# A change to a kernel

A Trainium2 kernel in raw Bass. Each change is traced through the code before it is run; then its result is given, and at the end why.

## The inputs

From the reference program:

~~~python
D_MODEL = 1024
BATCH = 1
SEQ = 256
DEPTH = 2
N_MIXERS = 2
EPS = 1e-6
ML_H = 4
ML_DV = 2 * D_MODEL // ML_H
ML_DQK = ML_DV // 2
ML_QK = ML_H * ML_DQK
ML_V = ML_H * ML_DV
ML_PROJ = 2 * ML_QK + 2 * ML_V + 2 * ML_H
ML_CHUNK = 64
CONV_K = 4
DA_DH = 64
DA_DV = 2 * DA_DH
DA_H = D_MODEL // DA_DV
DA_QK = DA_H * 2 * DA_DH
DA_PROJ = 2 * DA_QK + DA_H * DA_DV
DA_EPS = 1e-5
Q_BLOCK = 128
N_GROUPS = 4
EXPERTS_PER_GROUP = 8
N_EXPERTS = N_GROUPS * EXPERTS_PER_GROUP
TOP_K_IN_GROUP = 2
D_EXPERT = D_MODEL // 4
TOK_BLOCK = 128
kernel_name = 'hybrid_mlstm_diffattn_hmoe'
_drawn_inputs = setup_inputs
def setup_inputs(seed: int = 0) -> dict:
    key = jax.random.key(seed)
    ks = jax.random.split(key, 32)
    n_a = (DEPTH + 1) // 2
    n_b = DEPTH // 2
    D = D_MODEL
    def nrm(k, shape, scale):
        return jax.random.normal(k, shape, jnp.float32) * scale
    return {
        'x': nrm(ks[0], (BATCH, SEQ, D), 1.0),
        'norm_mix': 1.0 + nrm(ks[1], (DEPTH, D), 0.01),
        'norm_ffn': 1.0 + nrm(ks[2], (DEPTH, D), 0.01),
        'ml_w_in': nrm(ks[3], (n_a, D, ML_PROJ), D ** -0.5),
        'ml_conv': nrm(ks[4], (n_a, CONV_K, 2 * ML_QK), 0.5),
        'ml_b_i': nrm(ks[5], (n_a, ML_H), 0.1),
        'ml_b_f': jnp.linspace(3.0, 6.0, ML_H)[None, :] + nrm(ks[6], (n_a, ML_H), 0.01),
        'ml_norm': 1.0 + nrm(ks[7], (n_a, ML_V), 0.01),
        'ml_w_out': nrm(ks[8], (n_a, ML_V, D), ML_V ** -0.5),
        'da_w_in': nrm(ks[9], (n_b, D, DA_PROJ), D ** -0.5),
        'da_lq1': nrm(ks[10], (n_b, DA_DH), 0.1),
        'da_lk1': nrm(ks[11], (n_b, DA_DH), 0.1),
        'da_lq2': nrm(ks[12], (n_b, DA_DH), 0.1),
        'da_lk2': nrm(ks[13], (n_b, DA_DH), 0.1),
        'da_norm': 1.0 + nrm(ks[14], (n_b, DA_DV), 0.01),
        'da_w_out': nrm(ks[15], (n_b, DA_H * DA_DV, D), (DA_H * DA_DV) ** -0.5),
        'moe_w_group': nrm(ks[16], (DEPTH, D, N_GROUPS), D ** -0.5),
        'moe_b_group': nrm(ks[17], (DEPTH, N_GROUPS), 0.01),
        'moe_w_expert': nrm(ks[18], (DEPTH, D, N_EXPERTS), D ** -0.5),
        'moe_b_expert': nrm(ks[19], (DEPTH, N_EXPERTS), 0.01),
        'moe_w_gu': nrm(ks[20], (DEPTH, N_EXPERTS, D, 2 * D_EXPERT), D ** -0.5),
        'moe_w_down': nrm(ks[21], (DEPTH, N_EXPERTS, D_EXPERT, D), D_EXPERT ** -0.5),
        'final_norm': 1.0 + nrm(ks[22], (D,), 0.01),
    }
def setup_inputs(seed=0):
    import zlib
    import numpy as np
    out = dict(_drawn_inputs(seed))
    spreads = {}
    factors = {'ml_b_i': 64.0,
     'ml_norm': 12.755,
     'da_lq1': 6.59,
     'da_norm': 31.059,
     'moe_b_group': 26.403,
     'moe_b_expert': 10.792,
     'final_norm': 30.831,
     'norm_ffn': 6.371}
    for name, (base, spread) in spreads.items():
        noise = np.random.default_rng([zlib.crc32(name.encode()), seed]).standard_normal(out[name].shape)
        drawn = base * np.exp(spread * noise) if base else spread * noise
        out[name] = __import__('jax').numpy.asarray(drawn.astype(out[name].dtype))
    for name, factor in factors.items():
        out[name] = (out[name] * factor).astype(out[name].dtype)
    return out
~~~

## The kernel

This version passes the check below. Parts that the changes do not touch are left out, as marked.

~~~python
import math
from collections import deque
from contextlib import ExitStack
import concourse.bass as bass
from concourse import mybir
F32 = mybir.dt.float32
F32R = mybir.dt.float32r
BF16 = mybir.dt.bfloat16
I32 = mybir.dt.int32
U32 = mybir.dt.uint32
ALU = mybir.AluOpType
ACT = mybir.ActivationFunctionType
AX_X = mybir.AxisListType.X
P = 128
D = 1024
T = 256
NT = T // P
DC = D // P
EPS = 1e-6
HM = 4
DQK = 256
DV = 512
QC = 2 * HM * DQK // P
VM = HM * DV
VC = VM // P
TAPS = 4
HA = 8
DH = 64
DVA = 128
DA_EPS = 1e-5
G = 4
EG = 8
E = G * EG
F = D // 4
LOGITS = G + E
TOP = 8
LG_W = E + TOP
BIG = 1e30
# ... lines 39 to 47 stand in the diff
AFTER = (2, 4, 6, 7)
DA_BLOCKS = (0, 2, 1, 3, 4, 5)
QK_BANK = (0, 2, 4, 4)
SCORES_AT = (3, 8, 12, 16, 18, 21, 24, 26)
TURN_AT = (8, 12, 16, 18, 21, 24, 26, 29)
VALUES_AT = (25, 27, 28, 30)
VALUE_BANK = (7, 7, 7, 7, 7, 0, 1, 2)
AHEAD = 3
NPOS = 2 * T
W_TOP = 128
XS = NPOS + W_TOP
UE = 3
U_ML_IN = 24
U_ML_OUT = 8
U_MOE = UE * 44
U_DA_IN = 12
U_DA_OUT = 4
U0_ML_OUT = U_ML_IN
U0_MOE0 = U0_ML_OUT + U_ML_OUT
U0_DA_IN = U0_MOE0 + U_MOE
U0_DA_OUT = U0_DA_IN + U_DA_IN
U0_MOE1 = U0_DA_OUT + U_DA_OUT
U_ALL = U0_MOE1 + U_MOE
# ... lines 71 to 77 stand in the diff
N_OVER = 12
PART_W = 32
COL_RUNS = ((0, 0, N_RANK), (32, 0, N_WIDE), (64, 0, 1))
N_RANKED = sum(hi - lo for _, lo, hi in COL_RUNS)
C_RANKED = N_KEPT
C_OVER = C_RANKED + N_RANKED
N_COL = C_OVER + N_OVER
N_PICK = N_COL - N_KEPT
def ranked_column(base, rank):
    at = C_RANKED
    for b, lo, hi in COL_RUNS:
        if b == base and lo <= rank < hi:
            return at + rank - lo
        at += hi - lo
    raise ValueError((base, rank))
class Part:
    def __init__(self, slot, col, first):
        self.slot, self.col, self.first = slot, col, first
def slot_order():
    slots = [("kept", e) for e in range(N_KEPT)]
    over = 0
    for k, rank in enumerate(range(N_WIDE, N_RANK)):
        slots.append(("rank", rank))
        if k % 3 and over < N_OVER:
            slots.append(("over", over))
            over += 1
        if k % 5 == 1 and k < 15:
            slots.append(("rank", (1, 0, 2)[k // 5]))
    return slots
SLOTS = slot_order()
SLOT_COL = []
PARTS = []
LAST_PART = []
for _slot, (_kind, _k) in enumerate(SLOTS):
    if _kind == "kept":
        _own = [_k]
    elif _kind == "over":
        _own = [C_OVER + _k]
    else:
        _own = [ranked_column(_b, _k) for _b, _lo, _hi in COL_RUNS if _lo <= _k < _hi]
    SLOT_COL.append(_own[0])
    for _n, _col in enumerate(_own):
        PARTS.append(Part(_slot, _col, _n == 0))
    LAST_PART.append(len(PARTS) - 1)
N_SLOT = len(SLOTS)
UNITS_IN_ORDER = [(0, 0), (0, 1)]
for _slot in range(1, N_SLOT):
    UNITS_IN_ORDER += [(_slot, 0), (_slot, 1), (_slot - 1, 2)]
UNITS_IN_ORDER.append((N_SLOT - 1, 2))
UNIT_OF = {_own: _n for _n, _own in enumerate(UNITS_IN_ORDER)}
N_PART = len(PARTS)
COLS_MADE = 7 + P // PART_W * (2 + len(COL_RUNS)) + len(COL_RUNS)
OVER_PART = min(_n for _n, _part in enumerate(PARTS) if _part.col >= C_OVER)
def place_units():
    free = deque(range(RING))
    last = [None] * (RING + SPARE)
    places, prior = [], []
    for u in range(U_ALL):
        layer = 0 if u < U0_DA_IN else 1
        n = u - (U0_MOE0, U0_MOE1)[layer]
        if u in (U0_DA_IN, U0_DA_OUT):
            free = deque(p for p in free if p < RING)
        if 0 <= n < U_MOE and n in SPARE_AT[layer]:
# ... lines 141 to 147 stand in the diff
    return places, prior
PLACE, PRIOR = place_units()
NTH = [PLACE[:_u].count(_p) + 1 for _u, _p in enumerate(PLACE)]
RANK, CNT, CUM, LEFT, FROM, CAP, OVER, OVER_FROM, UNITS, BEFORE = range(1, 11)
C_CONV = 0
C_MLN = TAPS * QC
C_DAN = C_MLN + VC
N_COLS = C_DAN + 1
def program(nc, x, norm_mix, norm_ffn, ml_w_in, ml_conv, ml_b_i, ml_b_f, ml_norm, ml_w_out,
            da_w_in, da_lq1, da_lk1, da_lq2, da_lk2, da_norm, da_w_out,
            moe_w_group, moe_b_group, moe_w_expert, moe_b_expert, moe_w_gu, moe_w_down,
            final_norm, out):
    with ExitStack() as ctx:
        def sb(name, shape, dt=F32):
            return ctx.enter_context(nc.sbuf_tensor(name, shape, dt))
        def sem(name):
# ... lines 164 to 171 stand in the diff
        qkT = big[:, 0:QC * T].rearrange("p (c t) -> p c t", c=QC)
        v_sb = big[:, 4096:8192].rearrange("p (i v) -> p i v", i=NT)
        og = big[:, 8192:12288].rearrange("p (i v) -> p i v", i=NT)
        vA = big[:, 4096:6144].rearrange("p (i v) -> p i v", i=NT)
        Xs = big[:, 0:DC * XS].rearrange("p (c s) -> p c s", c=DC)
# ... lines 177 to 185 stand in the diff
        sT = wk[:, 1536:2304].rearrange("p (b n) -> p b n", b=2)
# ... lines 187 to 192 stand in the diff
        a_sb = wk[0:64, 768:1024].rearrange("p (b f) -> p b f", b=2)
        gr = wk[0:HM, 0:8 * T].rearrange("h (r t) -> h r t", t=T)
        hitT = sb("hitT", [P, 2, T], F32R)
        rel = sb("rel", [P, N_COL])
        rank_of = sb("rank_of", [E, N_RANKED])
        pick = sb("pick", [E, N_PICK])
        keys = wk[0:E, 1408:1440]
        keys_t = wk[0:E, 1440:1472]
        per_expert = sb("per_expert", [E, 16])
        kept_row = sb("kept_row", [E, E])
        kept_col = sb("kept_col", [E, 1])
        over_from = sb("over_from", [E, 8])
        over_no = sb("over_no", [E, N_OVER])
        col_cnt = sb("col_cnt", [P, N_COL])
        col_pos = sb("col_pos", [P, N_COL])
        first_at = sb("first_at", [1, N_COL], I32)
        expert_of = sb("expert_of", [1, N_COL], I32)
# ... lines 210 to 215 stand in the diff
        neg_ts = sb("neg_ts", [P, P])
        ident_b = sb("ident_b", [P, P], BF16)
        neg_qk = sb("neg_qk", [P, P], BF16)
        att_r = sb("att_r", [P, HA, 4])
        ones = sb("ones", [P, 1])
        ones_b = sb("ones_b", [P, P], BF16)
        earlier_b = sb("earlier_b", [P, P], BF16)
        earlier = sb("earlier", [E, E])
        expert_col = sb("expert_col", [E, 1])
        warm_in = sb("warm_in", [P, 1])
        warm_out = sb("warm_out", [P, 1])
        par_rows = sb("par_rows", [N_COLS, P])
        par = sb("par", [P, N_COLS])
        g_mix = sb("g_mix", [P, 2, DC])
        g_ffn = sb("g_ffn", [P, 2, DC])
        w_gate = sb("w_gate", [P, DC, 2 * HM])
        wg_h = wh[:, 2:4, :].rearrange("p b (k m) -> p (b k) m", m=P)
        wg_l = wl[:, 2:4, :].rearrange("p b (k m) -> p (b k) m", m=P)
        xnh = xTh[:, :, :].rearrange("p c t -> p (c t)").rearrange("p (i d) -> p i d", i=NT)
        xnl = xTl[:, :, :].rearrange("p c t -> p (c t)").rearrange("p (i d) -> p i d", i=NT)
        g_fin = big[:, SPARE_COL[0]:SPARE_COL[0] + D]
        hit = wh[:, 2:4, :]
        hit_1 = wl[:, 2:4, :]
        yh = wh[:, 0, :]
        yl = wl[:, 0, :]
        gT = wk[0:2 * HM, 2048:2048 + T]
        b_i = sb("b_i", [HM, 1])
        b_f = sb("b_f", [HM, 1])
        w_rout = sb("w_rout", [P, 2, DC, LOGITS])
        b_rout = sb("b_rout", [P, 2, NT, LOGITS])
        lam_s = sb("lam_s", [P, 8])
        st = sb("st", [P, 64])
        gc = sb("gc", [P, NT, 2 * HM])
        lg = sb("lg", [P, NT, LG_W])
        expert_no = sb("expert_no", [P, E])
        group_no = sb("group_no", [P, E])
        top = sb("top", [P, 2, NT, TOP])
        top_at = sb("top_at", [P, 2, NT, TOP], U32)
        rt = wk[:, 1024:1024 + 6 * NT * E].rearrange("p (n i e) -> p n i e", n=6, i=NT)
        asg = wk[:, 1472:1472 + NT * E // 2].bitcast(BF16).rearrange("p (i e) -> p i e", i=NT)
        zeros = sb("zeros", [P, E])
        rank_w = sb("rank_w", [P, E])
        ps = ctx.enter_context(nc.psum_tensor("ps", [P, 8, 512], F32))
        unit_loaded = [sem(f"unit_loaded{i}") for i in range(RING + SPARE)]
# ... lines 260 to 263 left out
        gu_mm = sem("gu_mm")
        sg_ready = sem("sg_ready")
        upper_copied = sem("upper_copied")
        pre_added = sem("pre_added")
        a_ready = sem("a_ready")
        a_T = sem("a_T")
        aT_ready = sem("aT_ready")
        y_mm = sem("y_mm")
        yh_made = sem("yh_made")
        yl_made = sem("yl_made")
        hitT_made = sem("hitT_made")
        put_mm = sem("put_mm")
        cnt_mm = sem("cnt_mm")
        pick_ready = sem("pick_ready")
        cols_mm = sem("cols_mm")
        experts_known = sem("experts_known")
        firsts_known = sem("firsts_known")
        units_known = sem("units_known")
        before_mm = sem("before_mm")
        over_picked = sem("over_picked")
        over_mm = sem("over_mm")
        over_known = sem("over_known")
        gates_known = sem("gates_known")
        pos_known = sem("pos_known")
        pos_mm = sem("pos_mm")
        wrow_mm = sem("wrow_mm")
        wrow_copied = sem("wrow_copied")
        small_split = sem("small_split")
        wg_zero = sem("wg_zero")
        xh_ready = sem("xh_ready")
        xl_ready = sem("xl_ready")
        gates_sel = sem("gates_sel")
        gates_copied = sem("gates_copied")
        pads_zero = sem("pads_zero")
        cols_made = sem("cols_made")
        asg_ready = sem("asg_ready")
# ... lines 300 to 305 stand in the diff
        g_mix_loaded = sem("g_mix_loaded")
        w_gate_loaded = sem("w_gate_loaded")
        conv_tap = sem("conv_tap")
        act_warm = sem("act_warm")
        warm_ready = sem("warm_ready")
        out_made = sem("out_made")
        res_T = sem("res_T")
        xrT_dve = sem("xrT_dve")
        xrT_act = sem("xrT_act")
        rms_ready = sem("rms_ready")
        xnh_ready = sem("xnh_ready")
        xnl_ready = sem("xnl_ready")
        par_loaded = sem("par_loaded")
        consts_loaded = sem("consts_loaded")
        tables_made = sem("tables_made")
        pool_step = sem("pool_step")
        par_T = sem("par_T")
        par_ready = sem("par_ready")
        act_step = sem("act_step")
        dve_step = sem("dve_step")
        squares = sem("squares")
        ms_ready = sem("ms_ready")
        root_ready = sem("root_ready")
        xn_ready = sem("xn_ready")
        xn_T = sem("xn_T")
        gates_mm = sem("gates_mm")
        gates_read = sem("gates_read")
        gate_exp = sem("gate_exp")
        gate_pre = sem("gate_pre")
        gate_rows = sem("gate_rows")
        gate_emt = sem("gate_emt")
        gate_cols_mm = sem("gate_cols_mm")
        gate_cols = sem("gate_cols")
        rows_bcast = sem("rows_bcast")
        conv_done = sem("conv_done")
        qk_ready = sem("qk_ready")
# ... lines 342 to 344 left out
        wt_ready = sem("wt_ready")
        s_ready = sem("s_ready")
        pv_mm = sem("pv_mm")
        hsq = sem("hsq")
        hms = sem("hms")
        hroot = sem("hroot")
        y_ready = sem("y_ready")
        y_T = sem("y_T")
        yh_ready = sem("yh_ready")
        yl_ready = sem("yl_ready")
        diag_ready = sem("diag_ready")
        res_done = sem("res_done")
        log_mm = sem("log_mm")
        gneg = sem("gneg")
        gsum = sem("gsum")
        ediff = sem("ediff")
        eexp = sem("eexp")
        lam_p = sem("lam_p")
        lam_e = sem("lam_e")
        asc_mm = sem("asc_mm")
        asc_max = sem("asc_max")
        aex = sem("aex")
        aw_ready = sem("aw_ready")
        aw_T = sem("aw_T")
        awT_ready = sem("awT_ready")
        apv = sem("apv")
        apv_read = sem("apv_read")
        att_sq = sem("att_sq")
        g_fin_loaded = sem("g_fin_loaded")
        out_ready = sem("out_ready")
        out_stored = sem("out_stored")
        wm_in = ml_w_in[0].rearrange("(p c) n -> p c n", c=DC)
        wd_in = da_w_in[0].rearrange("(p c) n -> p c n", c=DC)
        wm_out = ml_w_out[0].rearrange("(c p) n -> p c n", p=P)
        wd_out = da_w_out[0].rearrange("(c p) n -> p c n", p=P)
        def unit(u):
# ... lines 381 to 386 stand in the diff
        def unit_is_there(eng, u):
            eng.wait_ge(loaded(u), 16 * NTH[u])
# ... lines 389 to 395 stand in the diff
            else:
                sp.wait_ge(pv_mm, HM)
        def slot_free(sp, u):
            old = PRIOR[u]
            layer = 0 if u < U0_DA_IN else 1
            n = u - (U0_MOE0, U0_MOE1)[layer]
            if n in SPARE_AT[layer]:
                spare_free(sp, layer, SPARE_AT[layer].index(n))
            if old is None:
                return
            for stage, u0, n in MIX:
                if u0 <= old < u0 + n:
                    sp.wait_ge(l_made, 4 * (SPLIT0[stage] + old - u0 + 1))
                    return
            layer = 0 if old < U0_DA_IN else 1
            slot, k = UNITS_IN_ORDER[old - (U0_MOE0, U0_MOE1)[layer]]
            sp.wait_ge(gu_mm if k < 2 else y_mm, layer * N_PART + LAST_PART[slot] + 1)
        @block.sync
        def _(sp):
            def load(u, src, shape):
                slot_free(sp, u)
                dst = unit(u).rearrange("p (c n) -> p c n", c=shape)
                sp.dma_start(dst, src).then_inc(loaded(u), 16)
            def load_in(u0, w, blocks, u_block=0):
                for n, nb in enumerate(blocks):
                    for k in range(2):
                        load(u0 + 2 * (u_block + n) + k, w[:, 4 * k:4 * k + 4, nb * CH:(nb + 1) * CH], 4)
            def load_out(u0, w, units):
                for k in range(units):
                    load(u0 + k, w[:, 2 * k:2 * k + 2, :], 2)
            def moe(layer):
                gu = moe_w_gu[layer].rearrange("e (p c) f -> e p c f", c=DC)
                dn = moe_w_down[layer].rearrange("e (c p) n -> e p c n", c=2)
                u0 = (U0_MOE0, U0_MOE1)[layer]
                chosen = {}
                for n, (slot, j) in enumerate(UNITS_IN_ORDER):
# ... lines 432 to 437 left out
                    if j == 0:
                        if kind == "rank":
                            sp.wait_ge(experts_known, layer + 1)
                        else:
                            sp.wait_ge(over_known, layer + 1)
                        at = SLOT_COL[slot]
                        chosen[slot] = (sp.value_load(expert_of[0:1, at:at + 1], min_val=0, max_val=E - 1),
                                        sp.value_load(used[0:1, at:at + 1], min_val=0, max_val=1))
                    e, any_left = chosen[slot]
                    slot_free(sp, u)
                    src = gu[bass.ds(e, 1), :, 4 * j:4 * j + 4, :] if j < 2 else dn[bass.ds(e, 1), :, :, :]
                    sp.dma_start(unit(u).rearrange("p (c n) -> p c n", c=src.shape[2]),
                                 src.rearrange("e p c f -> p (e c) f"), cond=any_left).then_inc(loaded(u), 16)
            for i in range(NT):
                sp.dma_start(xres[:, i, :], x[0, i * P:(i + 1) * P, :]).then_inc(x_loaded, 16)
            sp.dma_start(g_mix[:], norm_mix.rearrange("l (p c) -> p l c", c=DC)).then_inc(g_mix_loaded, 16)
            sp.dma_start(w_gate[:], wm_in[:, :, U_ML_IN // 2 * 512:]).then_inc(w_gate_loaded, 16)
            load_in(0, wm_in, range(RING // 2))
            sp.dma_start(b_i[:], ml_b_i.rearrange("o h -> h o")).then_inc(consts_loaded, 16)
            sp.dma_start(b_f[:], ml_b_f.rearrange("o h -> h o")).then_inc(consts_loaded, 16)
            sp.dma_start(g_ffn[:], norm_ffn.rearrange("l (p c) -> p l c", c=DC)).then_inc(consts_loaded, 16)
            for layer in range(2):
                sp.dma_start(w_rout[:, layer, :, E:], moe_w_group[layer].rearrange("(p c) g -> p c g", c=DC)).then_inc(consts_loaded, 16)
                sp.dma_start(w_rout[:, layer, :, 0:E], moe_w_expert[layer].rearrange("(p c) g -> p c g", c=DC)).then_inc(consts_loaded, 16)
                for i in range(NT):
                    sp.dma_start(b_rout[:, layer, i, E:], moe_b_group[layer:layer + 1, :].to_broadcast([P, G])).then_inc(consts_loaded, 16)
                    sp.dma_start(b_rout[:, layer, i, 0:E], moe_b_expert[layer:layer + 1, :].to_broadcast([P, E])).then_inc(consts_loaded, 16)
            for n, src in enumerate((da_lq1, da_lk1, da_lq2, da_lk2)):
                sp.dma_start(lam_in[:, n, :], src.to_broadcast([P, DH])).then_inc(consts_loaded, 16)
            load_in(0, wm_in, range(RING // 2, U_ML_IN // 2), RING // 2)
# ... lines 468 to 472 left out
            last = max(u for u in range(U_ALL) if PLACE[u] == RING)
            slot, k = UNITS_IN_ORDER[last - U0_MOE1]
            sp.wait_ge(gu_mm if k < 2 else y_mm, N_PART + LAST_PART[slot] + 1)
            sp.dma_start(g_fin, final_norm.rearrange("(o d) -> o d", o=1).to_broadcast([P, D])).then_inc(g_fin_loaded, 16)
            for i in range(NT):
                sp.wait_ge(out_ready, i + 1)
                sp.dma_start(out[0, i * P:(i + 1) * P, :], xn[:, i, :]).then_inc(out_stored, 16)
            sp.wait_ge(out_stored, 16 * NT)
        @block.gpsimd
        def _(pool):
# ... lines 483 to 487 left out
            def done(ins):
                steps[0] += 1
                ins.then_inc(pool_step, 1)
                pool.wait_ge(pool_step, steps[0])
# ... lines 492 to 524 left out
            table(nc.gpsimd.memset(kept_row[:, 0:N_KEPT], float(KEPT_W)))
            table(nc.gpsimd.memset(kept_col[:], 0.0))
            table(nc.gpsimd.memset(kept_col[0:N_KEPT, :], float(KEPT_W)))
            table(nc.gpsimd.iota(over_from[:], [[32, 8]], base=0, channel_multiplier=0, allow_small_or_imprecise_dtypes=True))
            table(nc.gpsimd.iota(over_no[:], [[1, N_OVER]], base=0, channel_multiplier=0, allow_small_or_imprecise_dtypes=True))
            for p0 in range(0, P, PART_W):
                table(nc.gpsimd.iota(rel[p0:p0 + PART_W, 0:N_KEPT], [[0, N_KEPT]], base=1, channel_multiplier=1,
# ... lines 532 to 543 left out
            for layer in range(2):
# ... lines 545 to 549 left out
                nc.gpsimd.memset(Xs[:, :, NPOS:XS], 0.0).then_inc(pads_zero, 1)
                nc.gpsimd.memset(w_row[:, :, NPOS:XS], 0.0).then_inc(pads_zero, 1)
        @block.scalar
        def _(act):
# ... lines 554 to 571 left out
            def evac_T(n, g_col):
                for c in range(DC):
                    act.wait_ge(xn_T, 2 * n + c // 2 + 1)
                    nc.scalar.mul(xTh[:, c, :], ps[:, 4 + c // 2, c % 2 * T:(c % 2 + 1) * T], g_col[:, c:c + 1]).then_inc(xh_ready, 1)
# ... lines 576 to 583 left out
            def output(u0, ch0, chunks, T0, n, g_cols):
                def pair(b):
                    act.wait_ge(y_T, T0 // 2 + b + 1)
                    for c in (2 * b, 2 * b + 1):
                        nc.scalar.mul(xTh[:, c % DC, :], ps[:, 4 + b % 4, c % 2 * T:(c % 2 + 1) * T], g_cols(c)).then_inc(yh_ready, 1)
# ... lines 589 to 610 left out
            def ml_after(nb, k):
                c = 4 * nb + k
                if nb < 4:
# ... lines 614 to 617 left out
                    nc.scalar.mul(conv_u[:, c % 2, :], ps[:, c % 8, 0:T], w).then_inc(conv_tap, 1)
                if 0 < c <= QC:
                    act.wait_ge(conv_done, c)
                    nc.scalar.activation(qkT[:, c - 1, :], conv_u[:, (c - 1) % 2, :], ACT.Silu).then_inc(qk_ready, 1)
# ... lines 622 to 667 left out
            def experts(layer, first_two):
                n0 = layer * N_PART
                def window(n, at=None):
# ... lines 671 to 673 left out
                    if n == N_KEPT:
# ... lines 675 to 677 left out
                    if at is None:
                        at = act.value_load(first_at[0:1, part.col:part.col + 1], min_val=0, max_val=XS - PART_W)
                    nc.scalar.copy(xw[:, n % 2, :, :], Xs[:, :, bass.ds(at, PART_W)]).then_inc(xw_ready, 1)
# ... lines 681 to 702 left out
            def moe(layer):
                n = 2 * layer + 1
                warm(ACT.Sqrt)
                for i in range(NT):
# ... lines 707 to 713 left out
                    nc.scalar.mul(xnh[:, i, :], xres[:, i, :], st[:, 6 + i:7 + i]).then_inc(xnh_ready, 1)
# ... lines 715 to 723 left out
                first_two = [act.value_load(first_at[0:1, part.col:part.col + 1], min_val=0, max_val=XS - PART_W) for part in PARTS[0:2]]
                for c in range(0, DC, 2):
                    act.wait_ge(gath_mm, DC * layer + c + 1)
# ... lines 727 to 732 left out
            def da_after(nb, k):
                act.wait_ge(chunk_used, 4 * SPLIT0["da_in"] + 8 * (nb + 1))
                nc.scalar.copy(qkT[:, 4 * DA_BLOCKS[nb] + k, :], ps[:, QK_BANK[nb] + k // 2, k % 2 * T:(k % 2 + 1) * T]).then_inc(qk_ready, 1)
# ... lines 736 to 750 left out
            def head_squares(h):
# ... lines 752 to 754 left out
                for i in range(NT):
                    sq = nc.scalar.activation(conv_u[:, i, 0:DVA], og[:, i, h * DVA:(h + 1) * DVA], ACT.Square,
# ... lines 757 to 802 left out
        def _(dve):
            steps = [0]
            def done(ins):
                steps[0] += 1
                ins.then_inc(dve_step, 1)
                dve.wait_ge(dve_step, steps[0])
            def norm(n):
                for i in range(NT):
                    dve.wait_ge(squares, NT * n + i + 1)
                    nc.vector.tensor_scalar(st[:, 2 + i:3 + i], st[:, i:i + 1], 1.0 / D, EPS, ALU.mult, ALU.add).then_inc(ms_ready, 1)
# ... lines 813 to 820 left out
            def evac_T(n, g_col):
                for c in range(DC):
                    if c % 2 == 0:
                        dve.wait_ge(xh_ready, DC * (n // 2) + c + 2)
                    nc.vector.scalar_tensor_tensor(out=xTl[:, c, :], in0=ps[:, 4 + c // 2, c % 2 * T:(c % 2 + 1) * T],
# ... lines 826 to 834 left out
            def output(u0, ch0, chunks, T0, n, g_cols):
                def pair(b):
                    dve.wait_ge(yh_ready, T0 + 2 * b + 2)
                    for c in (2 * b, 2 * b + 1):
                        nc.vector.scalar_tensor_tensor(out=xTl[:, c % DC, :], in0=ps[:, 4 + b % 4, c % 2 * T:(c % 2 + 1) * T],
# ... lines 840 to 859 left out
            def low_rows(layer, i):
                dve.wait_ge(xnh_ready, NT * layer + i + 1)
                nc.vector.scalar_tensor_tensor(out=xnl[:, i, :], in0=xres[:, i, :], scalar=st[:, 6 + i:7 + i], in1=xnh[:, i, :].bitcast(F32),
                                               op0=ALU.mult, op1=ALU.subtract).then_inc(xnl_ready, 1)
            def router_input(layer, chunks_done):
# ... lines 865 to 868 left out
                def mean_square(i):
                    dve.wait_ge(squares, NT * n + i + 1)
                    nc.vector.tensor_scalar(st[:, 2 + i:3 + i], st[:, i:i + 1], 1.0 / D, EPS, ALU.mult, ALU.add).then_inc(ms_ready, 1)
# ... lines 872 to 906 left out
            nc.vector.tensor_copy(gT, ps[0:2 * HM, 7, 0:T]).then_inc(gates_copied, 1)
            def ml_after(nb, k):
# ... lines 909 to 911 left out
                u = conv_u[:, c % 2, :]
                src = ps[:, c % 8, 0:T]
                dve.wait_ge(conv_tap, c + 1)
                for tap in range(TAPS - 2, -1, -1):
                    lag = TAPS - 1 - tap
                    w = par[:, C_CONV + tap * QC + c:C_CONV + tap * QC + c + 1]
                    ins = nc.vector.scalar_tensor_tensor(out=u[:, lag:T], in0=src[:, 0:T - lag], scalar=w,
                                                         in1=u[:, lag:T], op0=ALU.mult, op1=ALU.add)
# ... lines 920 to 923 left out
            for nb in range(12):
# ... lines 925 to 940 left out
                if nb == 6:
                    dve.wait_ge(gates_sel, 1)
                    nc.vector.tensor_scalar(gr[:, 0, :], ps[0:HM, 7, 0:T], b_i[:, 0:1], None, ALU.add).then_inc(gates_read, 1)
                    nc.vector.tensor_scalar(gr[:, 4, :], ps[0:HM, 7, T:2 * T], b_f[:, 0:1], None, ALU.add).then_inc(gates_read, 1)
# ... lines 945 to 961 left out
            for h in range(HM):
                R = ps[:, h // 2, (h % 2) * T:(h % 2 + 1) * T]
                nc.vector.tensor_tensor(wT[:, h, 0:P], R[:, 0:P], neg_ts[:], ALU.add)
                nc.vector.tensor_copy(wT[:, h, P:T], R[:, P:T])
                nc.vector.tensor_tensor(wT[:, h, T:T + P], R[:, P:T], neg_ts[:], ALU.add).then_inc(dm_ready, 1)
# ... lines 967 to 1033 left out
            def experts(layer):
# ... lines 1035 to 1037 left out
                    nc.vector.tensor_tensor(pre, ps[0:64, 4 + n % 2, 0:256], upper, ALU.add).then_inc(pre_added, 1)
                def activated(n):
                    dve.wait_ge(sg_ready, n0 + n + 1)
                    if n >= 2:
                        dve.wait_ge(a_T, n0 + n - 1)
                    nc.vector.tensor_tensor(a_sb[:, n % 2, :], sg_sb, pre[:, 128:256], ALU.mult).then_inc(a_ready, 1)
                def a_turned(n):
                    at = dve.value_load(first_at[0:1, PARTS[n].col:PARTS[n].col + 1], min_val=0, max_val=XS - PART_W)
                    if n == 0:
                        dve.wait_ge(wrow_mm, layer + 1)
                        nc.vector.tensor_copy(w_row[:, 0, 0:NPOS], ps[:, 0, :]).then_inc(wrow_copied, 1)
                        dve.wait_ge(wrow_copied, layer + 1)
                    if n >= 2:
                        dve.wait_ge(y_mm, n0 + n - 1)
                    dve.wait_ge(a_T, n0 + n + 1)
                    nc.vector.tensor_tensor(aT[:, n % 2, :, :], ps[:, 6, 0:2 * PART_W].rearrange("p (k s) -> p k s", k=2),
                                            w_row[:, :, bass.ds(at, PART_W)].to_broadcast([P, 2, PART_W]), ALU.mult).then_inc(aT_ready, 1)
                def put_rows(n):
                    part = PARTS[n]
                    if n >= 2:
                        dve.wait_ge(put_mm, n0 + n - 1)
                    mine = col_pos[:, part.col:part.col + 1]
                    done(nc.vector.tensor_scalar(hitT[:, n % 2, :], pos_row[:, 0, :], mine, None, ALU.is_equal))
                    nc.vector.scalar_tensor_tensor(out=hitT[:, n % 2, :], in0=pos_row[:, 1, :], scalar=mine, in1=hitT[:, n % 2, :].bitcast(F32),
                                                   op0=ALU.is_equal, op1=ALU.add).then_inc(hitT_made, 1)
                def y_low(n):
                    dve.wait_ge(yh_made, n0 + n + 1)
                    nc.vector.tensor_tensor(yl[:, 0:8 * PART_W], ps[:, 7, 0:8 * PART_W], yh[:, 0:8 * PART_W].bitcast(F32),
                                            ALU.subtract).then_inc(yl_made, 1)
                for n in range(N_PART):
                    if n:
                        a_turned(n - 1)
                    added(n)
                    if n:
                        put_rows(n - 1)
                    activated(n)
# ... lines 1074 to 1080 stand in the diff
                        y_low(n - 1)
                a_turned(N_PART - 1)
                put_rows(N_PART - 1)
                y_low(N_PART - 1)
            def moe(layer):
                dve.wait_ge(rms_ready, NT * (layer + 1))
                for i in range(NT):
                    dve.wait_ge(log_mm, NT * layer + i + 1)
                    done(nc.vector.scalar_tensor_tensor(out=lg[:, i, 0:LOGITS], in0=ps[:, i, 0:LOGITS], scalar=st[:, 6 + i:7 + i],
                                                        in1=b_rout[:, layer, i, :], op0=ALU.mult, op1=ALU.add))
                def top_values(k, vals):
                    for i in range(NT):
                        last = nc.vector.max(top[:, k, i, :], vals[:, i, :])
                        if i < NT - 1:
                            last = done(last)
                    done(last)
                    for i in range(NT):
                        last = nc.vector.max_index(top_at[:, k, i, :], top[:, k, i, :], vals[:, i, :])
                        if i < NT - 1:
                            last = done(last)
                    done(last)
                def place(k, n, width):
                    return top_at[:, k, :, n:n + 1].to_broadcast([P, NT, width])
                def for_both(row):
                    return row[:].rearrange("p (o e) -> p o e", o=1).to_broadcast([P, NT, E])
                m32 = rt[:, 2, :, :]
                top_values(0, lg[:, :, E:LG_W])
                nc.vector.tensor_scalar(st[:, 18:20], top[:, 0, :, 0], -1.0, None, ALU.mult).then_inc(gneg, 1)
                done(nc.vector.tensor_tensor(m32, for_both(group_no), place(0, 0, E), ALU.not_equal))
                done(nc.vector.scalar_tensor_tensor(out=m32, in0=m32, scalar=-BIG, in1=lg[:, :, 0:E], op0=ALU.mult, op1=ALU.add))
                top_values(1, m32)
                for k in range(2):
                    last = nc.vector.tensor_tensor(rt[:, 3 + k, :, :], for_both(expert_no), place(1, k, E), ALU.is_equal)
                    if k == 0:
                        last = done(last)
                done(last)
# ... lines 1117 to 1132 left out
                for i in range(NT):
                    done(nc.vector.tensor_scalar(hit_1[:, i, :], iota, st[:, 56 + i:57 + i], None, ALU.is_equal))
                    nc.vector.scalar_tensor_tensor(out=hit[:, i, :], in0=iota, scalar=st[:, 58 + i:59 + i], in1=hit_1[:, i, :].bitcast(F32),
# ... lines 1136 to 1138 left out
                kept = slice(0, N_KEPT)
# ... lines 1140 to 1159 left out
                for c in range(1, DC, 2):
                    dve.wait_ge(gath_mm, DC * layer + c + 1)
# ... lines 1162 to 1252 left out
        def _(pe):
# ... lines 1254 to 1257 left out
            def input_T(n):
                if n:
                    pe.wait_ge(res_done, 4 * n)
                for i in range(NT):
                    pe.wait_ge(xn_ready, NT * (n // 2) + i + 1)
                    for c in range(DC):
                        col = (c % 2) * T + i * P
                        mm = pe.transpose(ps[:, 4 + c // 2, col:col + P], xn[:, i, c:D:DC], ident[:])
# ... lines 1266 to 1278 left out
            def project_T(ch0, nb, n):
                for c in range(DC):
# ... lines 1281 to 1284 left out
                    for cc in range(4):
                        mm = split_mm(ps[:, (nb % 2) * 4 + cc, 0:T], w_chunk(ch, slice(cc * P, (cc + 1) * P)),
# ... lines 1287 to 1295 left out
            def output(layer, ch0, chunks, T0, to_T, before):
                def pair(b):
                    if b >= 4:
                        pe.wait_ge(yl_ready, T0 + 2 * b - 6)
                    for c in (2 * b, 2 * b + 1):
                        before(c)
                        for i in range(NT):
                            mm = to_T(ps[:, 4 + b % 4, c % 2 * T + i * P:c % 2 * T + (i + 1) * P], c, i)
# ... lines 1304 to 1316 left out
                for i in range(NT):
                    for half in range(2):
# ... lines 1319 to 1328 left out
                        elif half == 0:
                            turn_residual(layer, 0)
            def turn_residual(layer, i):
                pe.wait_ge(res_done, 8 * layer + 2 * (i + 1))
                for c in range(DC):
                    mm = pe.transpose(ps[:, 4 + 2 * i + c // 4, c % 4 * P:(c % 4 + 1) * P], xres[:, i, c:D:DC], ident[:])
# ... lines 1335 to 1339 left out
            for c in range(DC):
                mm = split_mm(ps[:, 7, 0:T], (wg_h[:, c, :], wg_l[:, c, :]), (xTh[:, c, :], xTl[:, c, :]), c == 0, c == DC - 1)
            mm.then_inc(gates_mm, 1)
            def gate_parts():
# ... lines 1344 to 1350 left out
                for h in range(HM):
                    mm = pe.matmul(ps[:, h // 2, (h % 2) * T:(h % 2 + 1) * T], ident[0:HM, h:h + 1].to_broadcast([HM, P]), gr[:, 1, :], start=True, stop=True)
                mm.then_inc(rows_bcast, 1)
                pe.wait_ge(qk_ready, QC)
            def scores(h):
                if h >= 2:
                    pe.wait_ge(s_ready, h - 1)
                for s in range(2):
                    for c in range(2):
                        q, k = qkT[:, 2 * h + c, s * P:T], qkT[:, QC // 2 + 2 * h + c, s * P:(s + 1) * P]
                        mm = pe.matmul(ps[:, 2 + h % 2, s * T:s * T + T - s * P], k, q, start=(c == 0), stop=(c == 1))
                mm.then_inc(sc_mm, 1)
            for nb in range(12):
# ... lines 1364 to 1380 left out
                if nb == 5:
                    pe.wait_ge(conv_done, 16)
                    for g in range(2):
                        mm = pe.matmul(ps[0:HM, 7, g * T:(g + 1) * T], ident[0:2 * HM, g * HM:(g + 1) * HM], gT, start=True, stop=True)
# ... lines 1385 to 1412 left out
            def experts(layer):
                n0, u0 = layer * N_PART, (U0_MOE0, U0_MOE1)[layer]
                opened = set()
                def gate_up(n):
# ... lines 1417 to 1420 left out
                    for c in range(DC):
# ... lines 1422 to 1425 left out
                        for h in range(2):
                            q = c % 2 * 2 + h
                            mm = pe.matmul(ps[32 * q:32 * (q + 1), 4 + n % 2, 0:256], xw[:, n % 2, c, :], cols[:, h, :, :],
# ... lines 1429 to 1445 left out
                def down(n):
# ... lines 1447 to 1453 left out
                    for k in range(2):
                        for r in range(4):
                            mm = pe.matmul(ps[32 * r:32 * (r + 1), 7, 0:256], aT[:, n % 2, k, :], unit(u)[:, k * D + r * 256:k * D + (r + 1) * 256],
                                           start=(k == 0), stop=(k == 1), tile_position=(0, 32 * r))
                    mm.then_inc(y_mm, 1)
                def gate_row():
                    pe.wait_ge(gates_known, layer + 1)
                    for i in range(NT):
                        pe.matmul(ps[:, 0, :], st[:, 24 + i:25 + i].to_broadcast([P, P]), hit_1[:, i, :].bitcast(F32), start=(i == 0), stop=False)
                        mm = pe.matmul(ps[:, 0, :], st[:, 30 + i:31 + i].to_broadcast([P, P]), hit[:, i, :].bitcast(F32), start=False, stop=(i == NT - 1))
# ... lines 1464 to 1472 left out
                def position_row():
                    pe.wait_ge(pos_known, layer + 1)
                    for k in range(2):
                        for i in range(NT):
                            mm = pe.matmul(ps[:, 2, k * T + i * P:k * T + (i + 1) * P], st[:, 56 + 2 * k + i:57 + 2 * k + i].to_broadcast([P, P]), ident[:],
# ... lines 1478 to 1486 left out
                    if n == 1:
                        over_columns()
                    if n == 2:
                        pe.wait_ge(over_known, layer + 1)
                    if 0 < n <= N_PART:
                        turn_a(n - 1)
                    if n >= 2:
                        put(n - 2)
                    if 0 < n <= N_PART:
                        down(n - 1)
            def idle_products(n):
                for _ in range(n):
                    pe.matmul(ps[:, 7, 0:P], ident[:], ident[:], start=True, stop=True)
            def moe(layer):
                def logits(i, lo, hi):
                    for c in range(lo, hi):
                        if c == 0:
                            pe.wait_ge(xrT_dve, NT * layer + i + 1)
                        if c == 4:
                            pe.wait_ge(xrT_act, NT * layer + i + 1)
                        mm = pe.matmul(ps[:, i, 0:LOGITS], xrT[:, c, i * P:(i + 1) * P], w_rout[:, layer, c, :], start=(c == 0), stop=(c == DC - 1))
                    if hi == DC:
                        mm.then_inc(log_mm, 1)
                pe.wait_ge(small_split, 2)
                logits(0, 0, 4)
                turn_residual(layer, 1)
                logits(0, 4, DC)
                logits(1, 0, DC)
                idle_products(10)
                pe.wait_ge(asg_ready, layer + 1)
                pe.matmul(ps[:, 3, 0:E], ones_b[:], asg[:, 0, :], start=True, stop=False)
                pe.matmul(ps[:, 3, 0:E], ones_b[:], asg[:, 1, :], start=False, stop=True).then_inc(cnt_mm, 1)
                pe.matmul(ps[:, 5, 0:2 * E], earlier_b[:], asg.rearrange("p i e -> p (i e)"), start=True, stop=False, skip_group_check=True)
                pe.matmul(ps[:, 5, E:2 * E], ones_b[:], asg[:, 0, :], start=False, stop=True, skip_group_check=True).then_inc(rank_mm, 1)
                idle_products(8)
                for i in range(NT):
# ... lines 1523 to 1529 stand in the diff
                        mm = pe.matmul(ps[:, c, :], xnl[:, i, c:D:DC], hit[:, i, :], start=False, stop=(i == NT - 1))
                    mm.then_inc(gath_mm, 1)
                pe.wait_ge(pick_ready, layer + 1)
                pe.wait_ge(xs_dve, 4 * layer + 1)
                pe.matmul(ps[:, 1, 0:N_RANKED], per_expert[:, FROM:FROM + 1].to_broadcast([E, P]), pick[:, 0:N_RANKED], start=True, stop=True)
                pe.matmul(ps[:, 1, 64:64 + N_RANKED], per_expert[:, LEFT:LEFT + 1].to_broadcast([E, P]), pick[:, 0:N_RANKED], start=True, stop=True)
                pe.matmul(ps[0:1, 1, 128:128 + N_RANKED], expert_col[:], pick[:, 0:N_RANKED], start=True, stop=True).then_inc(cols_mm, 1)
                pe.wait_ge(xs_act, 4 * layer + 4)
                pe.wait_ge(xs_dve, 4 * layer + 4)
                experts(layer)
            moe(0)
            input_T(2)
            def a_scores(h):
                pe.wait_ge(qk_ready, QC + 8 + 8 * (h // 4))
                if h >= 2:
                    pe.wait_ge(aex, 4 * (h - 1))
                for i in range(NT):
                    for c in range(2):
                        bank = ps[:, 2 - 2 * (h % 2) + c, :]
                        lo, hi = i * P, (2 * i + 1) * P
                        part = slice(c * DH, (c + 1) * DH)
                        pe.matmul(bank[:, lo:hi], qkT[part, h, i * P:(i + 1) * P], qkT[part, HA + h, 0:(i + 1) * P],
                                  start=True, stop=False, skip_group_check=True)
                        mm = pe.matmul(bank[:, hi - P:hi], ident_b[:], neg_qk[:], start=False, stop=True, skip_group_check=True)
                mm.then_inc(asc_mm, 1)
            def turn_probs(h):
                pe.wait_ge(aw_ready, 2 * h + 2)
                if h:
                    pe.wait_ge(awT_ready, h)
                for n in range(3):
                    mm = pe.transpose(ps[:, 6, n * P:(n + 1) * P], ew[:, h % 2, 0, n * P:(n + 1) * P], ident[:])
                mm.then_inc(aw_T, 1)
            def values(h):
                pe.wait_ge(awT_ready, h + 1)
                if 0 < h and VALUE_BANK[h] == VALUE_BANK[h - 1]:
# ... lines 1565 to 1570 left out
            def project_half_banks(nb, c):
# ... lines 1572 to 1575 left out
                for cc in range(4):
                    dst = ps[:, QK_BANK[nb] + cc // 2, cc % 2 * T:(cc % 2 + 1) * T]
# ... lines 1578 to 1617 left out
def kernel(**inputs):
# ... lines 1619 to 1623 left out
    for name in _INS:
        a = _np.ascontiguousarray(inputs[name])
        arrays[f"in_{name}_dram"] = a
        args.append(nc.dram_tensor(f"in_{name}_dram", a.shape, mybir.dt.from_np(a.dtype), kind="ExternalInput").ap())
    args.append(nc.dram_tensor("out_0_dram", (1, T, D), F32, kind="ExternalOutput").ap())
# ... lines 1629 to 1631 left out
~~~

## The check

Each version is built for the chip and then run in the instruction-level simulator with its race detector on. The run must end, and the outputs must be finite and agree with the reference within bounds. A version can fail by a data race, a semaphore race, a deadlock, NaN or inf, wrong values, a read of memory that it has not written, or a refusal by the build. The simulator fills memory that was never written with NaN and refuses most reads of bytes that still belong to an earlier tile.

## Change 1, to the kernel above

~~~diff
--- before.py
+++ after.py
@@ -39,9 +39,10 @@
 LAMBDA_INIT = 0.8 - 0.6 * math.exp(-0.3 * 1)
 UNIT = 2048
 RING = 14
-SPARE = 2
-SPARE_COL = (5120, 7168)
-SPARE_AT = ((6, 10), (10, 11))
+SPARE_COL = (5120, 7168, 9216)
+ROUNDED, RESIDUAL = len(SPARE_COL), len(SPARE_COL) + 1
+SPARE = RESIDUAL + 1
+SPARE_AT = ((6, 10, 11, 17, 18), (10, 11, 12, 17, 18))
 CH = 512
 BUFS = 4
 ML_FIRST = 2
@@ -71,7 +72,7 @@
 SPLIT0 = {"ml_in": 0, "ml_out": U_ML_IN}
 SPLIT0["da_in"] = U_ML_IN + U_ML_OUT
 SPLIT0["da_out"] = SPLIT0["da_in"] + U_DA_IN
-N_KEPT = 6
+N_KEPT = 7
 KEPT_W = 32
 N_WIDE = 3
 N_RANK = E - N_KEPT
@@ -141,7 +142,8 @@
             p = RING + SPARE_AT[layer].index(n)
         else:
             p = free.popleft()
-        free.append(p)
+        if p - RING < ROUNDED:
+            free.append(p)
         places.append(p)
         prior.append(last[p])
         last[p] = u
@@ -164,8 +166,10 @@
             return ctx.enter_context(nc.semaphore(name))
         ring = sb("ring", [P, RING, UNIT])
         xres = sb("xres", [P, NT, D])
+        x_at = -(-nc.sbuf_base // 32) * 32
         xTh = sb("xTh", [P, DC, T], F32R)
         xTl = sb("xTl", [P, DC, T], F32R)
+        x_units = nc.alloc_sbuf_tensor_at("x_units", [P, 2, UNIT], F32, offset=x_at)
         wh = sb("wh", [P, BUFS, CH], F32R)
         wl = sb("wl", [P, BUFS, CH], F32R)
         big = sb("big", [P, 12 * 1024])
@@ -177,9 +181,7 @@
         xrT = big[:, 0:2048].rearrange("p (c t) -> p c t", c=DC)
         sq_out = big[:, 2048:3072]
         xn = big[:, 6144:8192].rearrange("p (i d) -> p i d", i=NT)
-        w_row = big[:, 9216:9216 + XS].rearrange("p (o s) -> p o s", o=1)
-        pos_row = big[:, 9856:9856 + 2 * T].rearrange("p (k t) -> p k t", k=2)
-        xw = big[:, 11264:11776].rearrange("p (b c s) -> p b c s", b=2, c=DC)
+        w_row = big[:, 11264:11264 + XS].rearrange("p (o s) -> p o s", o=1)
         wk = sb("wk", [P, 2304])
         wT = wk[:, 0:4 * 384].rearrange("p (h n) -> p h n", h=HM)
         ew = wk[:, 0:4 * 384].rearrange("p (b c n) -> p b c n", b=2, c=2)
@@ -187,6 +189,7 @@
         awT = [big[:, 6144 + 384 * h:6528 + 384 * h] for h in range(5)] + [big[:, 9216:9600], big[:, 9600:9984], big[:, 11264:11648]]
         diag = wk[:, 0:2 * HM * P].rearrange("p (h i t) -> p h i t", h=HM, i=NT)
         aT = wk[:, 0:128].rearrange("p (b k s) -> p b k s", b=2, k=2)
+        xw = wk[:, 1504:2016].rearrange("p (b c s) -> p b c s", b=2, c=DC)
         upper = wk[0:64, 128:384]
         pre = wk[0:64, 384:640]
         sg_sb = wk[0:64, 640:768]
@@ -210,6 +213,7 @@
         used = sb("used", [1, N_COL], I32)
         conv_u = sb("conv_u", [P, 2, T])
         iota = conv_u[:, :, :].rearrange("p b t -> p (b t)")
+        pos_row = conv_u
         lam_in = wk[:, 0:4 * DH].rearrange("p (n k) -> p n k", n=4)
         lam_x = wk[:, 4 * DH:6 * DH].rearrange("p (n k) -> p n k", n=2)
         ident = sb("ident", [P, P])
@@ -300,6 +304,7 @@
         rank_mm = sem("rank_mm")
         hit_ready = sem("hit_ready")
         gath_mm = sem("gath_mm")
+        rounded_used = sem("rounded_used")
         xs_act = sem("xs_act")
         xs_dve = sem("xs_dve")
         x_loaded = sem("x_loaded")
@@ -381,6 +386,8 @@
             p = PLACE[u]
             if p < RING:
                 return ring[:, p, :]
+            if p - RING >= ROUNDED:
+                return x_units[:, p - RING - ROUNDED, :]
             return big[:, SPARE_COL[p - RING]:SPARE_COL[p - RING] + UNIT]
         def loaded(u):
             return unit_loaded[PLACE[u]]
@@ -389,7 +396,11 @@
         block = ctx.enter_context(nc.Block())
         MIX = [("ml_in", 0, U_ML_IN), ("ml_out", U0_ML_OUT, U_ML_OUT), ("da_in", U0_DA_IN, U_DA_IN), ("da_out", U0_DA_OUT, U_DA_OUT)]
         def spare_free(sp, layer, spare):
-            if spare:
+            if spare == ROUNDED:
+                sp.wait_ge(rounded_used, layer + 1)
+            elif spare == RESIDUAL:
+                sp.wait_ge(gath_mm, DC * (layer + 1))
+            elif spare:
                 sp.wait_ge(y_T, VC // 2 + HA // 2 * layer)
             elif layer:
                 sp.wait_ge(apv, HA)
@@ -1074,7 +1085,7 @@
                     if n == 0:
                         over_pick(layer)
                         dve.wait_ge(pos_mm, layer + 1)
-                        done(nc.vector.tensor_copy(pos_row, ps[:, 2, :].rearrange("p (k t) -> p k t", k=2)))
+                        done(nc.vector.tensor_copy(pos_row[:], ps[:, 2, :].rearrange("p (k t) -> p k t", k=2)))
                     if n == 1:
                         columns(3, layer, C_OVER, N_COL, over_mm, over_known)
                     if n:
@@ -1523,7 +1534,8 @@
                     pe.wait_ge(hit_ready, 2 * layer + i + 1)
                     pe.wait_ge(xnh_ready, NT * layer + i + 1)
                     for c in range(DC):
-                        pe.matmul(ps[:, c, :], xnh[:, i, c:D:DC], hit[:, i, :], start=(i == 0), stop=False)
+                        mm = pe.matmul(ps[:, c, :], xnh[:, i, c:D:DC], hit[:, i, :], start=(i == 0), stop=False)
+                mm.then_inc(rounded_used, 1)
                 pe.wait_ge(xnl_ready, NT * (layer + 1))
                 for c in range(DC):
                     for i in range(NT):
~~~

### Trace

1. Hunks in order.
 - Constants: `SPARE` 2→5, `SPARE_COL` gains 9216, `ROUNDED`=3, `RESIDUAL`=4, new `SPARE_AT` tuples.
 - `N_KEPT` 6→7, which moves `N_RANK`, `PARTS` and the columns.
 - `place_units`: places 17 and 18 are never recycled.
 - `x_units` [P, 2, 2048], placed over `xTh` and `xTl`.
 - `w_row` moves from big 9216 to 11264; the old `pos_row` and `xw` slices of `big` go.
 - `xw` moves to wk 1504:2016.
 - `pos_row = conv_u`, also the storage of `iota`.
 - Semaphore `rounded_used`; `unit` and `spare_free` get the new places.
 - `pos_row[:]` in the copy.
 - `mm.then_inc(rounded_used, 1)` after the first gather pass.

2. Counts with `N_KEPT`=7. `N_RANK`=25. `slot_order`: 7 kept, ranks 3..24 = 22, overs at k=1,2,4,5,7,8,10,11,13,14,16,17 = 12, low ranks at k=1,6,11 = 3. The sum is 44, as `U_MOE = UE * 44` needs. `N_RANKED`=25+3+1=29, `N_COL`=7+29+12=48, `N_PICK`=41, `N_PART`=48. PSUM bank 1 takes 0:29, 64:93 and 128:157, all disjoint. `COLS_MADE` has no `N_KEPT` in it. `kept_col[0:N_KEPT, :]` starts at partition 0. The counts agree.

3. Could the 12 over parts be too few with one more kept expert? 256 tokens with two experts each make 512 rows, mean 16 per expert. A kept column holds 32 rows, and the three largest others have extra columns. Expert 6 only needs an over part past 32 rows. With logits from random weights, 12 further parts look ample, though the exact counts are not derivable by hand.

4. Placement, layer 0. Ring units: n=0..5, 7..9, 12..16 = 6+3+5 = 14. Spares: n=6, 10, 11, 17, 18. The 14 ring places hold the last 14 mixer units (6 of `ml_in`, 8 of `ml_out`), so every prior up to n=18 is a mixer unit and waits on `l_made`. n=19 pops the place of n=0, whose prior wait is `gu_mm`. Layer 1: n=0..9 and 13..16 = 14 ring, spares at 10, 11, 12, 17, 18; 12+4 mixer units stay on the ring because `free` is filtered to `p < RING`. Places 17 and 18 get `prior` None in layer 0 and the layer 0 unit in layer 1. Consistent.

5. Does the queue deadlock at n=17? The sync queue waits `rounded_used >= layer + 1`. PE reaches that increment through router logits, `asg_ready` and `hit_ready`, none of which needs a MoE unit in the printed lines. n=17 is (6,0) and n=18 is (6,1), since slot s starts at 2+3(s-1). Slot 7, the first rank slot, starts at n=20, so `experts_known` is waited on only later. At n=18 the wait is `gath_mm >= 8`, after the same gather. No cycle.

6. `x_units` bytes. `xTh` is 8*256 = 2048 fp32 = `UNIT`, as is `xTl`; `x_at` rounds `nc.sbuf_base` up to 32 before `xTh` is allocated, and 8192 bytes keeps that alignment. So unit 0 is `xTh`/`xnh` and unit 1 is `xTl`/`xnl`. No space is added.

7. Who still reads `xnl` when unit 1 is loaded? PE's second pass, ending with `mm.then_inc(gath_mm, 1)`; `gath_mm >= 8*(layer+1)` covers all of it. Matmuls complete in program order per the Trainium skill's TensorE page. Closed for PE.

8. Who still reads `xnh` when unit 0 is loaded? PE's first pass: `rounded_used` sits on its last matmul (i=1, c=7), outside both loops, so it rises once per layer. There is also a DVE reader: `low_rows` has `in1=xnh[:, i, :].bitcast(F32)` and signals `xnl_ready`. PE waits on `xnl_ready` only after the increment. So the DMA is ordered behind `low_rows` only if its calls precede the `hit` instructions whose `hit_ready` PE awaits. The call sites are in omitted lines (865 to 906, 1117 to 1132 or 1136 to 1138). `low_rows` stands beside `router_input` and takes a single i, which suits calls in earlier DVE gaps; DVE is a strict FIFO. This stays open as the main doubt.

9. Are `xTh` and `xTl` overwritten while the units are live? In layer 0 the next writer is `evac_T(2)` on ACT, after `xn_T`, which PE raises in `input_T(2)`, after `moe(0)`. PE has by then waited for and read slot 6. Layer 1 has no later evacuation into them. Closed.

10. Third spare, big 9216:11264. Layer 0 previously holds `og`; `spare_free` waits `y_T >= 8`, all transposes of 16 chunks. Layer 1 holds `og` and `awT[5]`, `awT[6]`; `y_T >= 12` follows `values` in PE order. `Xs` ends at 5120 and `w_row` starts at 11264. Closed.

11. `w_row`, big 11264:11904. Pool zeroes 11776:11904. Under `og` that is row i=1, columns 1536:1664; the old pads were row i=0, columns 1536:1664. The waits are in omitted lines 545 to 549, but a `y_T` type of wait covers both rows since a pair transposes both i. `awT[7]` ends at 11648, short of the pads. DVE's own write follows `wrow_mm`, a PE instruction after every earlier PE read. No conflict visible.

12. `xw`, wk 1504:2016. `asg` is 32 words at 1472:1504, `rt` ends at 1408, `keys_t` at 1472, `a_sb` at 1024: none overlaps. `sT` 1536:2304 and `gT` are mixer uses finished on PE before the gather. `ew` reaches 1536, sharing 32 words with `xw`, but its writes follow `asc_mm`, later on PE than the layer 0 experts, and in layer 1 `xw` is written after `gath_mm`. Closed.

13. `pos_row` over `iota`. `iota` is last read by the `hit` instructions, and DVE writes `pos_row` after `pos_mm`, which PE raises in `experts`, after the waits on `hit_ready`. So the old reads are done. Later `conv_u` writers are ACT's `head_squares` in attention, behind `put` and the residual. Layer 1 must rebuild `iota` after those squares already, which is later than every `put_rows` of layer 0. The tensor [P, 2, T] matches the [P, 2, 256] copy. Closed.

14. Weighing. No certain fault appears: counts, places, waits and overlays agree. The riskiest new access is the DMA into `xnh`; PE's side closes by `mm.then_inc(rounded_used, 1)`, DVE's side depends on `low_rows` preceding `hit_ready`, unprinted. If it did not, a data race would be the first failure. The forecast is a pass.

Verdict before the run: it passes the check (chance of passing: 69 in 100).

### Result

The version failed with a data race.

~~~text
RaceCondition: Single-core race (core 0)
WRITE(x_units_49) without proper synchronization with prior op READ(xTh) which is DVE instruction #322, but this WRITE is only synchronized with DVE instructions through #321. The current op is SDMA packets on HWDGE queue of SP (qSPDynamicHW) engines 0,1,2,3,4,5,6,7,8,9,10,11,12,13,14,15 (#72 on engine 0).
Prior Instruction I-8333 : DVE TensorScalarPtr wait:S[xnh_ready]>=2 out=[dt.float32r@xTl_set+1024:[[2048, 128], [1, 1024]]] in=[dt.float32@xres_set+1024:[[2048, 128], [1, 1024]], dt.float32@st_set+7:[[64, 128], [1, 1]], dt.float32@xTh_set+1024:[[2048, 128], [1, 1024]]] op0=AluOpType.mult reverse0=False op1=AluOpType.subtract reverse1=False apply_transpose=False is_tensor_scalar_addr=False is_scalar_tensor_tensor=True is_tensor_tensor_scan=False negate_second_output=False  update:S[xnl_ready]++1
Current Instruction I-161 :  SP DMACopy wait:S[rounded_used]>=1 out=[dt.float32@x_units_49_set:[[4096, 128], [1, 2048]]] in=[dt.float32@in_moe_w_gu_dram_set+3145728:[[4096, 128], [1, 2048]]] queue=qSPDynamicHW mode=Copy oob_is_err=True cce_op=AluOpType.bypass single_packet=False ant_dge_precooked=True  update:S[unit_loaded17]+=16
~~~

## Trying a fix

Step 8 left this fault open. The prior READ(xTh), I-8333 on DVE, is `low_rows` for i=1 (`wait:S[xnh_ready]>=2`, xTh offset 1024); the current WRITE, I-161, loads place 17 behind `S[rounded_used]>=1` alone. The repair has to order that load after both `xnl_ready` increments too; `gath_mm` already does so for place 18.

~~~diff
--- before.py
+++ after.py
@@ -399,4 +399,5 @@
             if spare == ROUNDED:
                 sp.wait_ge(rounded_used, layer + 1)
+                sp.wait_ge(xnl_ready, NT * (layer + 1))
             elif spare == RESIDUAL:
                 sp.wait_ge(gath_mm, DC * (layer + 1))
~~~

`low_rows` raises `xnl_ready` once per i, so `NT * (layer + 1)` covers DVE #322, while `rounded_used` still covers PE's first pass. PE already waits for the same count, before any expert unit is needed, so no new cycle should arise. Increments of layer 1 come after those counted in layer 0. The remaining risk is a second fault behind this one, in the moved `xw`, `w_row` or `pos_row`, whose guards partly stand in left-out lines. Chance of passing: 77 in 100.

The patched version passed the check.

The run confirms that ordering the load behind both `xnl_ready` increments removes the race and that no second fault shows in the check; the patched version was not run on a chip. The patch cures the fault and keeps the whole change. It gives up only the overlap of the place 17 load with `low_rows`, which was the race itself; the loads queued after it already stood behind the `gath_mm` wait at n=18. Place 18 needs no mending, since `gath_mm` follows PE's wait for `xnl_ready`.

## Why change 1 failed

A semaphore orders a write only behind the readers its increment follows. The rule comes from the code and the message. The Trainium skill's overview says that engines run in parallel and synchronize only through semaphores, so on a chip the DMA may overwrite `xnh` while DVE reads it and corrupt `xnl`. Before the change no load wrote these bytes, so none had to wait for their readers.

The trace in hindsight. Step 8 found the pair and the order that might be missing, then left it open. Step 14 wrote that the waits and overlays agree and forecast a pass; for place 17 the waits did not suffice. The guess that `low_rows` comes before the `hit` instructions rested on no printed line, and the message shows it false for i=1: the load is ordered behind DVE only through #321, and that call is #322.

The printed code gave more weight to the race. The first gather pass waits only on `hit_ready` and `xnh_ready`, and `pe.wait_ge(xnl_ready, NT * (layer + 1))` stands after `mm.then_inc(rounded_used, 1)`. A reader whose own semaphore PE awaits only after the increment should have lowered the forecast, although the call site was not printed.

Step 7 is sound for unit 1, and what it says of PE holds for DVE as well. The patched version gives unit 0 the same cover against `low_rows`.

To carry over. When a DMA is given a buffer that others read, list its readers on every engine and check that each of them comes before at least one of the increments that the DMA awaits; an increment placed before a wait on one reader's signal does not by itself cover that reader.
